# A change to a kernel

A Trainium2 kernel in Tile. Each change is traced through the code before it is run; then its result is given, and at the end why.

## The reference

~~~python
import numpy as np
def setup_inputs():
    return {
        "x": np.random.randn(8192, 8192).astype(np.float32),
    }
def reference(x: np.ndarray) -> np.ndarray:
    return np.var(x, axis=1)
import numpy as _np_drawn
_drawn = setup_inputs
def setup_inputs():
    _np_drawn.random.seed(267945924)
    return _drawn()
~~~

## The kernel

This version passes the check below.

~~~python
from contextlib import ExitStack
import concourse.bass as bass
import concourse.tile as tile
from concourse import mybir
from concourse.masks import make_identity
from concourse._compat import with_exitstack
FP32 = mybir.dt.float32
ACTF = mybir.ActivationFunctionType
ALU = mybir.AluOpType
class Counted:
    def __init__(self, engine, sem):
        self.engine, self.sem, self.n = engine, sem, 0
    def mark(self, ins):
        ins.then_inc(self.sem, 1)
        self.n += 1
        return (self.sem, self.n)
@with_exitstack
def kernel_body(
    ctx: ExitStack,
    tc: tile.TileContext,
    x: bass.AP,
    out: bass.AP,
):
    nc = tc.nc
    P = 128
    n, m = x.shape
    F = nc.vector.BN_STATS_FMAX
    J = 2
    NT = n // (P * J)
    H = m // 2
    SLOTS = 3
    NA = 5120
    x_t = x.rearrange("(t p j) f -> t p (j f)", p=P, j=J)
    out_tj = out.rearrange("(t q) -> t q", q=P * J)
    x_r = x.rearrange("(r p) f -> r p f", p=P)
    out_r = out.rearrange("(r p) -> r p", p=P)
    def sbuf(name, shape):
        return nc.alloc_sbuf_tensor(name, shape, FP32).ap()
    slots = [sbuf(f"slot{i}", [P, J * m]) for i in range(SLOTS)]
    ssq = sbuf("ssq", [P, J, NT])
    means = sbuf("means", [P, J * (SLOTS + 1)])
    mv = [sbuf(f"mv{j}", [P, 33]) for j in range(J)]
    vl = [sbuf(f"vl{j}", [P, P]) for j in range(J)]
    parts = sbuf("parts", [P, 2])
    tmp = sbuf("tmp", [P, 9])
    ident = sbuf("ident", [P, P])
    vs = sbuf("vs", [NT - 1, P, J])
    tail = [2048, 2048, 1024] + [F] * 5 + [F // 2] * 2
    nb = len(tail) - 3
    st = [sbuf("st0", [P, m // F * 6]), sbuf("st1", [P, nb * 6 + 3])]
    pair = nc.alloc_psum_tensor("pair", [P, H], FP32).ap()
    half = sbuf("half", [P, H // 2])
    vp = pair[0 : NT - 1, H - F : H - F + J * P].rearrange("t (j p) -> t j p", j=J)
    stored = nc.alloc_semaphore("stored")
    sem = tc.alloc_semaphore
    V, A, G, T = (Counted(e, sem(f"done_{s}")) for e, s in
                  ((nc.vector, "v"), (nc.scalar, "a"), (nc.gpsimd, "g"), (nc.tensor, "t")))
    landed = [sem(f"landed{i}") for i in range(SLOTS)]
    averaged, gathered = sem("averaged"), sem("gathered")
    sp = nc.sync
    def wait(engine, *marks):
        for s, v in marks:
            engine.wait_ge(s, v)
    def row_sum(acc, src, scale, *marks, junk=None, mark=True):
        wait(nc.vector, *marks)
        w = src.shape[1]
        junk = pair if junk is None else junk
        ins = nc.vector.tensor_tensor_reduce(
            out=junk[:, 0 : w // 2], in0=src[:, 0 : w // 2], in1=src[:, w // 2 : w],
            scale=scale, scalar=0.0, op0=ALU.add, op1=ALU.add, accum_out=acc)
        return V.mark(ins) if mark else ins
    def row_sq(mean, src, acc, *marks):
        wait(nc.scalar, *marks)
        return A.mark(nc.scalar.activation(out=src, in_=src, func=ACTF.Square, bias=mean, scale=-1.0, accum_out=acc))
    def piece(dst, src, *marks):
        wait(sp, *marks)
        s = sem(f"piece{len(pieces)}")
        sp.dma_start(out=dst, in_=src).then_inc(s, 16)
        pieces.append((s, 16))
        return pieces[-1]
    pieces = []
    def rows_of(t):
        return [slots[t % SLOTS][:, j * m : (j + 1) * m] for j in range(J)]
    with tc.tile_critical(no_gpsimd_drain=True):
        wait(nc.gpsimd, G.mark(nc.gpsimd.memset(ident, 0.0)))
        make_identity(nc, ident, nomemset=True)
        nc.gpsimd.memset(st[1][:, nb * 6 : nb * 6 + 1], float(NA))
        for j in range(J):
            nc.gpsimd.memset(mv[j], 0.0)
        nc.gpsimd.memset(ssq[:, :, NT - 1 : NT], 0.0)
        ready = G.mark(nc.gpsimd.memset(tmp, 0.0))
        early = []
        free = [(A.sem, J * (t + 1)) for t in range(NT - 1)]
        for t in range(NT - 2):
            if t >= SLOTS:
                wait(sp, free[t - SLOTS])
            load = sp.dma_start(out=slots[t % SLOTS], in_=x_t[t]).then_inc(landed[t % SLOTS], 16)
            if t < SLOTS:
                early.append(load.ins.name)
        v, a = nc.vector, nc.scalar
        rounds = (NT - 2) // SLOTS
        with v.Fori(0, rounds):
            for s in range(SLOTS):
                for j, row in enumerate(rows_of(s)):
                    c = s * J + j
                    got = [(landed[s], 16)] if j == 0 else []
                    row_sum(means[:, c : c + 1], row, 1.0 / m, *got, mark=False).then_inc(averaged, 1)
                    done = v.drain()
                    if j == 0:
                        done.then_inc(landed[s], -16)
        wait(a, ready)
        a.activation(out=tmp[:, 0:1], in_=ssq[:, 0, NT - 1 : NT], func=ACTF.Square)
        with a.Fori(0, rounds) as i:
            for s in range(SLOTS):
                for j, row in enumerate(rows_of(s)):
                    c = s * J + j
                    a.wait_ge(averaged, 1).then_inc(averaged, -1)
                    a.activation(out=row, in_=row, func=ACTF.Square, bias=means[:, c : c + 1], scale=-1.0,
                                 accum_out=ssq[:, j, bass.ds(i * SLOTS + s, 1)]).then_inc(A.sem, 1)
        A.n = J * (NT - 2)
        t = NT - 2
        whole, rows, c = slots[t % SLOTS], rows_of(t), J * SLOTS
        got = [piece(whole[:, lo:hi], x_t[t, :, lo:hi], *([free[t - SLOTS]] if lo == 0 else []))
               for lo, hi in ((0, m), (m, m + H), (m + H, 2 * m))]
        ok = row_sum(means[:, c : c + 1], rows[0], 1.0 / m, got[0])
        row_sq(means[:, c : c + 1], rows[0], ssq[:, 0, t : t + 1], ok)
        row_sum(parts[:, 0:1], rows[1][:, 0:H], 1.0 / m, got[1], junk=half[:, 0:2048])
        ok = row_sum(parts[:, 1:2], rows[1][:, H:m], 1.0 / m, got[2], ok, junk=pair[:, H // 2 :])
        summed = ok
        wait(a, ok)
        ok = A.mark(a.activation(out=means[:, c + 1 : c + 2], in_=parts[:, 0:1], func=ACTF.Identity,
                                 bias=parts[:, 1:2]))
        all_sq = row_sq(means[:, c + 1 : c + 2], rows[1], ssq[:, 1, t : t + 1], ok)
        r = J * (NT - 1)
        rows = rows_of(NT - 1)
        got = []
        for j, widths in enumerate(([2048] * 4, tail)):
            lo = 0
            for w in widths:
                got.append(((lo, w), piece(rows[j][:, lo : lo + w], x_r[r + j, :, lo : lo + w],
                                           *([free[NT - 1 - SLOTS]] if not got else []))))
                lo += w
        first, second = got[:4], got[4:]
        def bn(j, i, lo, w, *marks):
            wait(nc.vector, *marks)
            return V.mark(nc.vector.bn_stats(out=st[j][:, i * 6 : i * 6 + 6], in_=rows[j][:, lo : lo + w]))
        def variances(j, *marks):
            wait(v, *marks)
            ok = V.mark(v.bn_aggr(out=mv[j][:, 0:2], in_=st[j]))
            wait(v, ok)
            return V.mark(v.transpose(vl[j][:, 0:32], mv[j][:, 1:33]))
        def store(dst, src, *marks):
            wait(sp, *marks)
            return sp.dma_start(out=dst, in_=src).then_inc(stored, 16)
        for i in range(m // F):
            ok = bn(0, i, i * F, F, *([first[i // 4][1]] if i % 4 == 0 else [summed] if i == 1 else [ready] if i == 2 else []))
        k, s2, s3, m_a, d, e, q1, q2, q3 = [tmp[:, i : i + 1] for i in range(9)]
        parts1 = [(rows[1][:, lo : lo + w], ok) for (lo, w), ok in second[:3]]
        ok_k = row_sum(k, parts1[0][0], 1.0 / 2048, parts1[0][1], junk=pair[:, 0:1024])
        sq1 = row_sq(k, parts1[0][0], q1, ok_k)
        lines0 = variances(0, ok)
        wait(nc.tensor, ready, all_sq)
        for j in range(J):
            t_ok = T.mark(nc.tensor.transpose(vp[:, j], ssq[:, j, 0 : NT - 1], ident))
        wait(v, t_ok)
        vs_ok = V.mark(v.tensor_scalar(out=vs.rearrange("t p j -> t j p"), in0=vp, scalar1=1.0 / m, scalar2=None,
                                       op0=ALU.mult))
        ok2 = row_sum(s2, parts1[1][0], 1.0 / NA, parts1[1][1], junk=pair[:, 1024:2048])
        sq2 = row_sq(k, parts1[1][0], q2, ok2)
        ok3 = row_sum(s3, parts1[2][0], 1.0 / NA, parts1[2][1], junk=half)
        sq3 = row_sq(k, parts1[2][0], q3, ok3)
        g = nc.gpsimd
        b = nb * 6
        def small(ins, *marks):
            return G.mark(ins)
        wait(g, ok2)
        ok = small(g.tensor_scalar(out=m_a, in0=k, scalar1=2048.0 / NA, scalar2=0.0, op0=ALU.mult, op1=ALU.add))
        wait(g, ok)
        ok = small(g.tensor_tensor(out=m_a, in0=m_a, in1=s2, op=ALU.add))
        wait(g, ok, ok3)
        ok = small(g.tensor_tensor(out=st[1][:, b + 1 : b + 2], in0=m_a, in1=s3, op=ALU.add))
        wait(g, ok)
        ok = small(g.tensor_tensor(out=d, in0=st[1][:, b + 1 : b + 2], in1=k, op=ALU.subtract))
        wait(g, ok)
        ok = small(g.tensor_tensor(out=e, in0=d, in1=d, op=ALU.mult))
        wait(g, ok)
        ok = small(g.tensor_scalar(out=e, in0=e, scalar1=float(NA), scalar2=0.0, op0=ALU.mult, op1=ALU.add))
        wait(g, ok, sq1)
        ok = small(g.tensor_tensor(out=q1, in0=q1, in1=e, op=ALU.subtract))
        wait(g, ok)
        wait(g, sq2)
        ok = small(g.tensor_tensor(out=q2, in0=q2, in1=q1, op=ALU.add))
        wait(g, ok, sq3)
        g_ok = small(g.tensor_tensor(out=st[1][:, b + 2 : b + 3], in0=q3, in1=q2, op=ALU.add))
        for i, ((lo, w), ok) in enumerate(second[3:]):
            ok = bn(1, i, lo, w, ok, *([g_ok] if i == nb - 1 else []))
        ok = variances(1, ok)
        for b, (eng, copy) in enumerate(((v, v.tensor_copy), (a, a.copy), (g, g.tensor_copy)), 1):
            wait(eng, ok)
            copy(out=vl[1][0:1, b * 32 : b * 32 + 32], in_=vl[1][b * 32 : b * 32 + 1, 0:32]).then_inc(gathered, 1)
        store(out_r[r].rearrange("(b k) -> b k", k=32), vl[0][0::32, 0:32], lines0)
        store(out_tj[0:16], vs[0:16], vs_ok)
        store(out_tj[16 : NT - 1], vs[16 : NT - 1])
        last = store(out_r[r + 1 : r + 2], vl[1][0:1, :], (gathered, 3)).ins.name
    tc.close()
    tc.compile()
    blocks = nc.main_func.blocks
    nc.gpsimd.wait_ge(stored, 64).then_inc(stored, -64)
    inner = next(blk for blk in blocks if any(ins.name == last for ins in blk.instructions))
    leave = next(blk for blk in blocks if "after_critical" in blk.name)
    said = [ins for ins in leave.instructions if ins.engine == sp.engine][:2]
    leave.instructions = [ins for ins in leave.instructions if ins not in said]
    at = [ins.name for ins in inner.instructions].index(last) - 1
    inner.instructions = inner.instructions[:at] + said + inner.instructions[at:]
    loads = []
    for blk in blocks:
        for i in reversed(range(len(blk.instructions))):
            if blk.instructions[i].name in early:
                loads.insert(0, blk.instructions.pop(i))
    entry = blocks[0].instructions
    at = next(i for i, ins in enumerate(entry)
              if ins.engine == sp.engine and isinstance(ins, mybir.InstDrain))
    for i, ins in enumerate(loads):
        entry.insert(at + i, ins)
_INS = ['x']
_OUTS = [((8192,), 'float32')]
def kernel(**inputs):
    import numpy as _np
    import concourse.bacc as _bacc
    import concourse.tile as _tile
    from concourse import mybir as _mybir
    from concourse.bass_utils import run_bass_kernel_spmd as _run
    nc = _bacc.Bacc("TRN2", target_bir_lowering=False, num_devices=1)
    arrays, args = {}, []
    for name in _INS:
        a = _np.ascontiguousarray(inputs[name])
        if a.dtype.kind in "iu":
            a = a.astype(_np.int64)
        arrays[f"in_{name}_dram"] = a
        args.append(nc.dram_tensor(f"in_{name}_dram", a.shape, _mybir.dt.from_np(a.dtype), kind="ExternalInput").ap())
    for i, (shape, dtype) in enumerate(_OUTS):
        dt = _mybir.dt.from_np(_np.dtype(dtype))
        args.append(nc.dram_tensor(f"out_{i}_dram", shape, dt, kind="ExternalOutput").ap())
    with _tile.TileContext(nc) as tc:
        kernel_body(tc, *args)
    r = _run(nc, [arrays], core_ids=[0])
    got = tuple(r.results[0][f"out_{i}_dram"] for i in range(len(_OUTS)))
    return got[0]
~~~

## The check

Each version is built for the chip and then run in the instruction-level simulator with its race detector on. The run must end, and the outputs must be finite and agree with the reference within bounds. A version can fail by a data race, a semaphore race, a deadlock, NaN or inf, wrong values, a read of memory that it has not written, or a refusal by the build. The simulator fills memory that was never written with NaN and refuses most reads of bytes that still belong to an earlier tile. Tile gives a tile its slot at its first write; tiles of one tag take their slots in the order in which the code first writes them, while other ready work may be reordered; a deadlock over slots is found when the kernel is built.

## Change 1, to the kernel above

~~~diff
--- before.py
+++ after.py
@@ -5,6 +5,7 @@
 from concourse.masks import make_identity
 from concourse._compat import with_exitstack
 FP32 = mybir.dt.float32
+BF16 = mybir.dt.bfloat16
 ACTF = mybir.ActivationFunctionType
 ALU = mybir.AluOpType
 class Counted:
@@ -29,28 +30,30 @@
     NT = n // (P * J)
     H = m // 2
     SLOTS = 3
-    NA = 5120
+    K = 1024
     x_t = x.rearrange("(t p j) f -> t p (j f)", p=P, j=J)
     out_tj = out.rearrange("(t q) -> t q", q=P * J)
     x_r = x.rearrange("(r p) f -> r p f", p=P)
     out_r = out.rearrange("(r p) -> r p", p=P)
     def sbuf(name, shape):
         return nc.alloc_sbuf_tensor(name, shape, FP32).ap()
-    slots = [sbuf(f"slot{i}", [P, J * m]) for i in range(SLOTS)]
-    ssq = sbuf("ssq", [P, J, NT])
-    means = sbuf("means", [P, J * (SLOTS + 1)])
-    mv = [sbuf(f"mv{j}", [P, 33]) for j in range(J)]
-    vl = [sbuf(f"vl{j}", [P, P]) for j in range(J)]
-    parts = sbuf("parts", [P, 2])
-    tmp = sbuf("tmp", [P, 9])
+    rows_all = sbuf("rows", [P, SLOTS * J * m])
+    slots = [rows_all[:, i * J * m : (i + 1) * J * m] for i in range(SLOTS)]
+    ssq = sbuf("ssq", [P, J * NT])
+    means = sbuf("means", [P, J * SLOTS])
+    mv, vl = sbuf("mv", [P, 33]), sbuf("vl", [P, P])
+    tmp = sbuf("tmp", [P, 32])
     ident = sbuf("ident", [P, P])
-    vs = sbuf("vs", [NT - 1, P, J])
-    tail = [2048, 2048, 1024] + [F] * 5 + [F // 2] * 2
-    nb = len(tail) - 3
-    st = [sbuf("st0", [P, m // F * 6]), sbuf("st1", [P, nb * 6 + 3])]
-    pair = nc.alloc_psum_tensor("pair", [P, H], FP32).ap()
-    half = sbuf("half", [P, H // 2])
-    vp = pair[0 : NT - 1, H - F : H - F + J * P].rearrange("t (j p) -> t j p", j=J)
+    vs, line = sbuf("vs", [NT - 1, P, J]), sbuf("line", [1, P])
+    tail = [("B", 3 * F), ("A", 2048), ("B", 3 * F), ("A", 1344), ("A", 704), ("B", 384), ("B", 352), ("B", 288)]
+    NA = sum(w for by, w in tail if by == "A")
+    nb = sum(-(-w // F) for by, w in tail if by == "B")
+    st = sbuf("st", [P, nb * 6 + 3])
+    junk_p = nc.alloc_psum_tensor("junk_p", [P, H], FP32).ap()
+    junk_s = nc.alloc_sbuf_tensor("junk_s", [P, H], BF16).ap()
+    turned = junk_p[:, H - F : H]
+    vp = turned[0 : NT - 1, 0 : J * P].rearrange("t (j p) -> t j p", j=J)
+    lp = turned[0:1, J * P : J * P + P]
     stored = nc.alloc_semaphore("stored")
     sem = tc.alloc_semaphore
     V, A, G, T = (Counted(e, sem(f"done_{s}")) for e, s in
@@ -61,17 +64,17 @@
     def wait(engine, *marks):
         for s, v in marks:
             engine.wait_ge(s, v)
-    def row_sum(acc, src, scale, *marks, junk=None, mark=True):
+    def row_sum(acc, src, scale, junk, *marks, mark=True):
         wait(nc.vector, *marks)
         w = src.shape[1]
-        junk = pair if junk is None else junk
         ins = nc.vector.tensor_tensor_reduce(
-            out=junk[:, 0 : w // 2], in0=src[:, 0 : w // 2], in1=src[:, w // 2 : w],
+            out=junk, in0=src[:, 0 : w // 2], in1=src[:, w // 2 : w],
             scale=scale, scalar=0.0, op0=ALU.add, op1=ALU.add, accum_out=acc)
         return V.mark(ins) if mark else ins
-    def row_sq(mean, src, acc, *marks):
+    def row_sq(mean, src, acc, *marks, out=None):
         wait(nc.scalar, *marks)
-        return A.mark(nc.scalar.activation(out=src, in_=src, func=ACTF.Square, bias=mean, scale=-1.0, accum_out=acc))
+        return A.mark(nc.scalar.activation(out=src if out is None else out, in_=src, func=ACTF.Square, bias=mean,
+                                           scale=-1.0, accum_out=acc))
     def piece(dst, src, *marks):
         wait(sp, *marks)
         s = sem(f"piece{len(pieces)}")
@@ -84,10 +87,8 @@
     with tc.tile_critical(no_gpsimd_drain=True):
         wait(nc.gpsimd, G.mark(nc.gpsimd.memset(ident, 0.0)))
         make_identity(nc, ident, nomemset=True)
-        nc.gpsimd.memset(st[1][:, nb * 6 : nb * 6 + 1], float(NA))
-        for j in range(J):
-            nc.gpsimd.memset(mv[j], 0.0)
-        nc.gpsimd.memset(ssq[:, :, NT - 1 : NT], 0.0)
+        nc.gpsimd.memset(st[:, nb * 6 : nb * 6 + 1], float(NA))
+        nc.gpsimd.memset(mv, 0.0)
         ready = G.mark(nc.gpsimd.memset(tmp, 0.0))
         early = []
         free = [(A.sem, J * (t + 1)) for t in range(NT - 1)]
@@ -104,104 +105,120 @@
                 for j, row in enumerate(rows_of(s)):
                     c = s * J + j
                     got = [(landed[s], 16)] if j == 0 else []
-                    row_sum(means[:, c : c + 1], row, 1.0 / m, *got, mark=False).then_inc(averaged, 1)
-                    done = v.drain()
-                    if j == 0:
-                        done.then_inc(landed[s], -16)
+                    junk = junk_s if j else junk_p
+                    row_sum(means[:, c : c + 1], row, 1.0 / m, junk, *got, mark=False).then_inc(averaged, 1)
+                v.drain().then_inc(landed[s], -16)
         wait(a, ready)
-        a.activation(out=tmp[:, 0:1], in_=ssq[:, 0, NT - 1 : NT], func=ACTF.Square)
+        a.activation(out=tmp[:, 31:32], in_=tmp[:, 30:31], func=ACTF.Square)
         with a.Fori(0, rounds) as i:
-            for s in range(SLOTS):
-                for j, row in enumerate(rows_of(s)):
-                    c = s * J + j
-                    a.wait_ge(averaged, 1).then_inc(averaged, -1)
-                    a.activation(out=row, in_=row, func=ACTF.Square, bias=means[:, c : c + 1], scale=-1.0,
-                                 accum_out=ssq[:, j, bass.ds(i * SLOTS + s, 1)]).then_inc(A.sem, 1)
+            with a.Fori(0, J * SLOTS) as c:
+                a.wait_ge(averaged, 1).then_inc(averaged, -1)
+                row = rows_all[:, bass.ds(c * m, m)]
+                a.activation(out=row, in_=row, func=ACTF.Square, bias=means[:, bass.ds(c, 1)], scale=-1.0,
+                             accum_out=ssq[:, bass.ds(i * (J * SLOTS) + c, 1)]).then_inc(A.sem, 1)
         A.n = J * (NT - 2)
+        looped = (A.sem, A.n)
         t = NT - 2
-        whole, rows, c = slots[t % SLOTS], rows_of(t), J * SLOTS
-        got = [piece(whole[:, lo:hi], x_t[t, :, lo:hi], *([free[t - SLOTS]] if lo == 0 else []))
-               for lo, hi in ((0, m), (m, m + H), (m + H, 2 * m))]
-        ok = row_sum(means[:, c : c + 1], rows[0], 1.0 / m, got[0])
-        row_sq(means[:, c : c + 1], rows[0], ssq[:, 0, t : t + 1], ok)
-        row_sum(parts[:, 0:1], rows[1][:, 0:H], 1.0 / m, got[1], junk=half[:, 0:2048])
-        ok = row_sum(parts[:, 1:2], rows[1][:, H:m], 1.0 / m, got[2], ok, junk=pair[:, H // 2 :])
-        summed = ok
-        wait(a, ok)
-        ok = A.mark(a.activation(out=means[:, c + 1 : c + 2], in_=parts[:, 0:1], func=ACTF.Identity,
-                                 bias=parts[:, 1:2]))
-        all_sq = row_sq(means[:, c + 1 : c + 2], rows[1], ssq[:, 1, t : t + 1], ok)
+        part = []
+        for j in range(J):
+            part.append(piece(rows_of(t)[j], x_t[t, :, j * m : (j + 1) * m], *([free[t - SLOTS]] if j == 0 else [])))
         r = J * (NT - 1)
         rows = rows_of(NT - 1)
-        got = []
-        for j, widths in enumerate(([2048] * 4, tail)):
+        third, last_row = [], []
+        for j, (widths, got) in enumerate((([H, H], third), ([w for _, w in tail], last_row))):
             lo = 0
             for w in widths:
-                got.append(((lo, w), piece(rows[j][:, lo : lo + w], x_r[r + j, :, lo : lo + w],
-                                           *([free[NT - 1 - SLOTS]] if not got else []))))
+                ok = piece(rows[j][:, lo : lo + w], x_r[r + j, :, lo : lo + w],
+                           *([free[NT - 1 - SLOTS]] if not third else []))
+                got.append((rows[j][:, lo : lo + w], ok))
                 lo += w
-        first, second = got[:4], got[4:]
-        def bn(j, i, lo, w, *marks):
-            wait(nc.vector, *marks)
-            return V.mark(nc.vector.bn_stats(out=st[j][:, i * 6 : i * 6 + 6], in_=rows[j][:, lo : lo + w]))
-        def variances(j, *marks):
-            wait(v, *marks)
-            ok = V.mark(v.bn_aggr(out=mv[j][:, 0:2], in_=st[j]))
-            wait(v, ok)
-            return V.mark(v.transpose(vl[j][:, 0:32], mv[j][:, 1:33]))
+        g = nc.gpsimd
+        cols = iter(range(30))
+        def col():
+            i = next(cols)
+            return tmp[:, i : i + 1]
+        def small(*marks, two=None, **args):
+            wait(g, *marks)
+            return G.mark(g.tensor_tensor(**args) if two is None else g.tensor_scalar(scalar2=two, **args))
+        def excess(k, w, rest, n, *marks, mean=None):
+            d, e = col(), col()
+            if mean is None:
+                ok = small(*marks, out=d, in0=k, scalar1=w / n - 1.0, two=rest, op0=ALU.mult, op1=ALU.add)
+            else:
+                ok = small(*marks, out=d, in0=mean, in1=k, op=ALU.subtract)
+            return e, small(ok, out=e, in0=d, scalar1=float(n), two=d, op0=ALU.mult, op1=ALU.mult)
+        junks = [[junk[:, 0 : K // 2], junk[:, K // 2 : H]] for junk in (junk_p, junk_s)]
+        spare = rows_of(NT - 3)
+        for j, row in enumerate(rows_of(t)):
+            k, rest = col(), col()
+            c = J * t + j
+            k_ok = row_sum(k, row[:, 0:K], 1.0 / K, junks[j][0], part[j])
+            r_ok = row_sum(rest, row[:, K:m], 1.0 / m, junks[j][1])
+            summed = r_ok
+            q = col()
+            q_ok = row_sq(k, row, q, k_ok, *([looped] if j == 0 else []), out=spare[j])
+            first_sq = q_ok if j == 0 else first_sq
+            e, ok = excess(k, K, rest, m, r_ok)
+            full = small(ok, q_ok, out=ssq[:, c : c + 1], in0=q, in1=e, op=ALU.subtract)
+        k, rest, qa, qb, sm = [col() for _ in range(5)]
+        k_ok = row_sum(k, third[0][0], 2.0 / m, junk_p[:, 0 : H // 2], third[0][1], summed)
+        qa_ok = row_sq(k, third[0][0], qa, k_ok)
+        r_ok = row_sum(rest, third[1][0], 1.0 / m, junk_s[:, 0 : H // 2], third[1][1])
+        qb_ok = row_sq(k, third[1][0], qb, third[1][1], first_sq, out=spare[0][:, 0:H])
+        e, ok = excess(k, H, rest, m, r_ok)
+        ok = small(ok, qa_ok, out=sm, in0=qa, in1=e, op=ALU.subtract)
+        line_ok = small(ok, qb_ok, out=ssq[:, r : r + 1], in0=qb, in1=sm, op=ALU.add)
+        wait(nc.tensor, ready, full)
+        for j in range(J):
+            t_ok = T.mark(nc.tensor.transpose(vp[:, j], ssq[:, j : r : J], ident))
+        wait(nc.tensor, line_ok)
+        l_ok = T.mark(nc.tensor.transpose(lp, ssq[:, r : r + 1], ident))
+        spare = iter((None, spare[0][:, H : H + 1344], spare[0][:, H + 1344 : H + 2048]))
+        i, k, part_ok, mean = 0, None, [], st[:, nb * 6 + 1 : nb * 6 + 2]
+        spots = iter((junk_p[:, H // 2 : H // 2 + 1024], junk_s[:, H // 2 : H // 2 + 672],
+                      junk_s[:, H // 2 + 672 : H // 2 + 672 + 352]))
+        for n_piece, ((by, w), (src, got)) in enumerate(zip(tail, last_row)):
+            if by == "A":
+                acc, q = col(), col()
+                ok = row_sum(acc, src, 1.0 / (w if k is None else NA), next(spots), got)
+                if k is None:
+                    k, k_w, k_ok = acc, w, ok
+                part_ok.append((acc, ok, q, row_sq(k, src, q, k_ok if k is acc else got, out=next(spare))))
+            else:
+                for at in range(0, w, F):
+                    final = n_piece == len(tail) - 1
+                    wait(v, *([got] if at == 0 else []), *([g_ok] if final else []))
+                    ok = V.mark(v.bn_stats(out=st[:, i * 6 : i * 6 + 6], in_=src[:, at : min(at + F, w)]))
+                    i += 1
+            if n_piece == 1:
+                wait(v, t_ok)
+                vs_ok = V.mark(v.tensor_scalar(out=vs.rearrange("t p j -> t j p"), in0=vp, scalar1=1.0 / m,
+                                               scalar2=None, op0=ALU.mult))
+            if len(part_ok) == 3 and by == "A":
+                (_, ok1, q1, q1_ok), (s2, ok2, q2, q2_ok), (s3, ok3, q3, q3_ok) = part_ok
+                sm, sm2 = col(), col()
+                g_ok = small(ok2, out=sm, in0=k, scalar1=k_w / NA, two=s2, op0=ALU.mult, op1=ALU.add)
+                g_ok = small(g_ok, ok3, out=mean, in0=sm, in1=s3, op=ALU.add)
+                e, g_ok = excess(k, None, None, NA, g_ok, mean=mean)
+                g_ok = small(g_ok, q1_ok, out=q1, in0=q1, in1=e, op=ALU.subtract)
+                g_ok = small(g_ok, q2_ok, out=sm2, in0=q2, in1=q1, op=ALU.add)
+                g_ok = small(g_ok, q3_ok, out=st[:, nb * 6 + 2 : nb * 6 + 3], in0=q3, in1=sm2, op=ALU.add)
+        wait(a, l_ok)
+        row_ok = A.mark(a.activation(out=line, in_=lp, func=ACTF.Copy, scale=1.0 / m))
+        wait(v, ok)
+        ok = V.mark(v.bn_aggr(out=mv[:, 0:2], in_=st))
+        wait(v, ok)
+        ok = V.mark(v.transpose(vl[:, 0:32], mv[:, 1:33]))
+        for b, (eng, copy) in enumerate(((v, v.tensor_copy), (a, a.copy), (g, g.tensor_copy)), 1):
+            wait(eng, ok)
+            copy(out=vl[0:1, b * 32 : b * 32 + 32], in_=vl[b * 32 : b * 32 + 1, 0:32]).then_inc(gathered, 1)
         def store(dst, src, *marks):
             wait(sp, *marks)
             return sp.dma_start(out=dst, in_=src).then_inc(stored, 16)
-        for i in range(m // F):
-            ok = bn(0, i, i * F, F, *([first[i // 4][1]] if i % 4 == 0 else [summed] if i == 1 else [ready] if i == 2 else []))
-        k, s2, s3, m_a, d, e, q1, q2, q3 = [tmp[:, i : i + 1] for i in range(9)]
-        parts1 = [(rows[1][:, lo : lo + w], ok) for (lo, w), ok in second[:3]]
-        ok_k = row_sum(k, parts1[0][0], 1.0 / 2048, parts1[0][1], junk=pair[:, 0:1024])
-        sq1 = row_sq(k, parts1[0][0], q1, ok_k)
-        lines0 = variances(0, ok)
-        wait(nc.tensor, ready, all_sq)
-        for j in range(J):
-            t_ok = T.mark(nc.tensor.transpose(vp[:, j], ssq[:, j, 0 : NT - 1], ident))
-        wait(v, t_ok)
-        vs_ok = V.mark(v.tensor_scalar(out=vs.rearrange("t p j -> t j p"), in0=vp, scalar1=1.0 / m, scalar2=None,
-                                       op0=ALU.mult))
-        ok2 = row_sum(s2, parts1[1][0], 1.0 / NA, parts1[1][1], junk=pair[:, 1024:2048])
-        sq2 = row_sq(k, parts1[1][0], q2, ok2)
-        ok3 = row_sum(s3, parts1[2][0], 1.0 / NA, parts1[2][1], junk=half)
-        sq3 = row_sq(k, parts1[2][0], q3, ok3)
-        g = nc.gpsimd
-        b = nb * 6
-        def small(ins, *marks):
-            return G.mark(ins)
-        wait(g, ok2)
-        ok = small(g.tensor_scalar(out=m_a, in0=k, scalar1=2048.0 / NA, scalar2=0.0, op0=ALU.mult, op1=ALU.add))
-        wait(g, ok)
-        ok = small(g.tensor_tensor(out=m_a, in0=m_a, in1=s2, op=ALU.add))
-        wait(g, ok, ok3)
-        ok = small(g.tensor_tensor(out=st[1][:, b + 1 : b + 2], in0=m_a, in1=s3, op=ALU.add))
-        wait(g, ok)
-        ok = small(g.tensor_tensor(out=d, in0=st[1][:, b + 1 : b + 2], in1=k, op=ALU.subtract))
-        wait(g, ok)
-        ok = small(g.tensor_tensor(out=e, in0=d, in1=d, op=ALU.mult))
-        wait(g, ok)
-        ok = small(g.tensor_scalar(out=e, in0=e, scalar1=float(NA), scalar2=0.0, op0=ALU.mult, op1=ALU.add))
-        wait(g, ok, sq1)
-        ok = small(g.tensor_tensor(out=q1, in0=q1, in1=e, op=ALU.subtract))
-        wait(g, ok)
-        wait(g, sq2)
-        ok = small(g.tensor_tensor(out=q2, in0=q2, in1=q1, op=ALU.add))
-        wait(g, ok, sq3)
-        g_ok = small(g.tensor_tensor(out=st[1][:, b + 2 : b + 3], in0=q3, in1=q2, op=ALU.add))
-        for i, ((lo, w), ok) in enumerate(second[3:]):
-            ok = bn(1, i, lo, w, ok, *([g_ok] if i == nb - 1 else []))
-        ok = variances(1, ok)
-        for b, (eng, copy) in enumerate(((v, v.tensor_copy), (a, a.copy), (g, g.tensor_copy)), 1):
-            wait(eng, ok)
-            copy(out=vl[1][0:1, b * 32 : b * 32 + 32], in_=vl[1][b * 32 : b * 32 + 1, 0:32]).then_inc(gathered, 1)
-        store(out_r[r].rearrange("(b k) -> b k", k=32), vl[0][0::32, 0:32], lines0)
         store(out_tj[0:16], vs[0:16], vs_ok)
         store(out_tj[16 : NT - 1], vs[16 : NT - 1])
-        last = store(out_r[r + 1 : r + 2], vl[1][0:1, :], (gathered, 3)).ins.name
+        store(out_r[r : r + 1], line, row_ok)
+        last = store(out_r[r + 1 : r + 2], vl[0:1, :], (gathered, 3)).ins.name
     tc.close()
     tc.compile()
     blocks = nc.main_func.blocks
~~~

### Trace

1. Hunks in order.
 - BF16 is added. NA becomes a sum over the tail and K=1024.
 - The three slots become views of one `rows_all`. `ssq` is flat [P,64], `means` has 6 columns and `tmp` 32. There is one `mv`/`vl`/`st`, plus a new `line`.
 - Junk becomes PSUM `junk_p` (8 banks) and SBUF bf16 `junk_s`. `turned` is its last 512 columns, with `vp` and `lp` inside.
 - `row_sum` takes junk positionally and `row_sq` gains `out`.
 - The Vector loop alternates junks, with one drain per slot clearing `landed[s]`. The Scalar loop is nested with register offsets.
 - The tail is rewritten: blocks 30, row 62 and row 63, with the small arithmetic on GpSimd.
 - There are four stores, and row 62 now leaves through `line`.

2. Space in bytes per partition: 196608 rows + 256 + 24 + 132 + 512 + 128 + 512 + 1024 + 512 + 228 (`st`, 57 floats) + 8192 = 208128. The Trainium skill's SBUF page gives about 208 KiB usable, 212992 bytes. The old total was about 208520, so this one is slightly smaller. PSUM is 16 KiB, all eight banks, as before.

3. Tail widths: 1536+2048+1536+1344+704+384+352+288 = 8192. A parts: 2048+1344+704 = 4096 = NA. B parts give 3+3+1+1+1 = 9 = nb, and `i` ends at 9. `bn_stats` widths never exceed 512.

4. Vector loop, trip 0: wait landed[0]≥16, sum row 0 into `junk_p`, sum row 1 into `junk_s`, drain with -16. The next slot writes `junk_p` after that drain, so the removed inner drain guarded only a junk that is no longer shared. Each sum writes a different `means` column. Trip 1 rewrites means[0] only after load 3, which waited for A≥2, so Scalar has finished with it.

5. Can the moved -16 collide with the next load's +16? Load 3 waits for Scalar's square of row 1, which needs that row's `averaged` increment but not the drain. The clear and the new increment are therefore unordered. The only waiter on landed[s] is Vector, whose next wait follows its own drain. The value it sees is 16-16 plus the new arrivals, and 16 still needs all of them. No foreign increment can satisfy the wait. `averaged` already mixes an unordered increment and decrement in this way.

6. Scalar nested loop: c runs 0..5 with row offset c*8192, at most 40960+8192 = 49152, the exact width. The column is i*6+c: first trip 0, middle i=5,c=3 gives 33 (t=16,j=1), last 59. This matches J*t+j. 60 increments match A.n. Register-offset `in_` and bias are new; the old code had only a register-offset accumulator. No printed line forbids them.

7. Block 30: slot 0 waits free[27]=56. Block 31: slot 1 waits free[28]=58. Spare is slot 2, and `looped`=60 covers its last square. Only j=0 names that wait, but j=1 follows on the same queue. Vector's `rest` sum reads `row` while the square writes elsewhere, so nobody writes under it.

8. Vector's direct wait on `ready` is gone, yet it writes `tmp` and later reads `mv` and `st`. The order is ready → Scalar's `wait(a, ready)` → A≥56 → SP → DMA → part[0] → Vector. That chain closes it.

9. Junk widths in block 30: 512 for K and 3584 for 7168, matching `junks`. Row 62 uses 2048 in each junk, and `summed` orders the overwrite. Tail spots are 1024, 672 and 352, the halves of the A widths, all in areas whose writers precede `summed`. Only the sums' discarded outputs are bf16; the accumulators are fp32 columns of `tmp`. The Trainium skill describes VectorE compute as fp32 inside, and the 16-bit writes land in SBUF, not PSUM.

10. Algebra: d = k*(w/n-1)+rest is mean-k, and e = n*d*d. Block 30 uses q-e. Row 62 uses qb+(qa-e), with k scaled by 2/m over 4096 elements. Row 63 has mean = k/2+s2+s3 and M2 = q1-e+q2+q3. All agree with variance times count.

11. Columns of `tmp`: 10 for block 30, 7 for row 62, 6+2+2 for row 63, total 27 of 30. Columns 30 and 31 serve the warm-up activation and lie inside the memset.

12. Scalar outputs: qa is in place after k_ok. qb goes to spare[0][0:4096] after `first_sq`. The first A part is in place after its own sum. The next two use 4096..5440 and 5440..6144 of spare[0], disjoint from qb. Their bias k is already waited for.

13. Transposes: `ssq[:, j:62:2]` has 31 columns, fitting vp's 31 partitions. `full` comes from GpSimd after r_ok of j=1, so Vector's earlier write across bank 7 is complete. Vector's later PSUM junk is banks 0-3 and then 4-5. Data in bank 7 is written before each read: vp by t_ok, lp by l_ok.

14. Does bank 7 itself stay exclusive? PE writes lp after `line_ok`, while Vector reads vp after `t_ok` only. Both touch quadrant 0 of bank 7, at columns 256-383 and 0-255. No semaphore orders these two, nor Scalar's lp read against Vector's vp read. The Trainium skill's PSUM page counts collisions by bank × quadrant. By elapsed time the lp transpose follows qb, on row 62's second half. Vector must still take 1 MiB of row 63 after a 0.75 MiB piece and sum it before reading vp. Scalar reads lp only after its last two squares. Bytes are disjoint and overlap looks unlikely, but this stays an open risk.

15. Deadlock: Vector at t_ok needs `full`, which needs squares whose k_ok came earlier. Scalar at l_ok needs line_ok, built only on earlier work. The last bn waits g_ok, which needs q3_ok, and its `got` is independent. No cycle.

16. End: transpose gives variances on vl rows 0,32,64,96; three copies raise `gathered` to 3. `line` is [1,128] for row 62. Stores are 4×16 = 64, matching the final wait.

17. Weighing: values, slots and waits close. The riskiest new access is bank 7 shared by lp and vp; disjoint columns and `wait(v, t_ok)` keep the data right, while bank exclusivity rests on timing. A bank-level conflict report is the main alternative, then a builder refusal of register-offset operands. A pass is the forecast, with moderate confidence.

Verdict before the run: it passes the check (chance of passing: 62 in 100).

### Result

The version failed with a data race.

~~~text
PsumBankConflict: PSUM bank conflict (core 0): PE WRITE(junk_p) and the earlier DVE READ(junk_p) both use PSUM bank 7, partitions 0-31, and nothing orders them: the earlier instruction is DVE instruction #138 and engine PE is only synchronized with DVE instructions through #132.
Prior Instruction I-233 : DVE TensorScalarPtr wait:S[done_t]>=2 out=[dt.float32@vs_set:[[256, 31], [1, 2], [2, 128]]] in=[dt.float32@junk_p_set+3584:[[4096, 31], [1, 256]], 0.0001220703125] op0=AluOpType.mult reverse0=False op1=AluOpType.bypass reverse1=False apply_transpose=False is_tensor_scalar_addr=False is_scalar_tensor_tensor=False is_tensor_tensor_scan=False negate_second_output=False  update:S[done_v]++1
Current Instruction I-223 :  PE Matmult wait:S[done_g]>=12 out=[dt.float32@junk_p_set+3840:[[4096, 1], [1, 128]]] in=[dt.float32@ident_set:[[128, 128], [1, 128]], dt.float32@ssq_set+62:[[64, 128], [1, 1]]] start_tensor_calc=True stop_tensor_calc=True is_transpose=True tile_size=(128, 32) tile_position=(0, 0)  update:S[done_t]++1
~~~

## Trying a fix

Step 14 found this: DVE I-233 reads `vp` at +3584 and PE I-223 writes `lp` at +3840, both bank 7, quadrant 0. PE knows DVE only through #132, not #138. Moving `lp` to idle bank 6 also separates Scalar's `lp` read from the `vp` read.

~~~diff
--- before.py
+++ after.py
@@ -54,5 +54,5 @@
     turned = junk_p[:, H - F : H]
     vp = turned[0 : NT - 1, 0 : J * P].rearrange("t (j p) -> t j p", j=J)
-    lp = turned[0:1, J * P : J * P + P]
+    lp = junk_p[0:1, H - 2 * F : H - 2 * F + P]
     stored = nc.alloc_semaphore("stored")
     sem = tc.alloc_semaphore
~~~

`lp` becomes columns 3072 to 3199, bank 6. Its last Vector writer is block 30's j=0 `rest` sum, which `line_ok` follows. Row 62's junk ends at column 2048 and the tail's at 3072, so neither enters bank 6. No wait, count or allocation changes. The remaining risk is a second fault in the end phase that this stop hid; a pass is likely. Chance of passing: 88 in 100.

The patched version passed the check.

The run confirms that the check passes with `lp` moved to bank 6; the patched version was not run on a chip. The patch cures the fault: PE's `lp` write and Vector's `vp` read no longer share a bank. It adds no wait and gives up no part of the change. The other place to mend is the order: issue the `lp` transpose after a PE wait on `vs_ok`.

## Why change 1 failed

The rule is the Trainium skill's, on its PSUM page: a TensorE write and a VectorE read on one bank and quadrant at once raise `PSUM_COLLISION`, disjoint columns included, with wrong read data likely. A run on a chip meets the fault only if the two overlap in time.

Before the change, `vp` was the only output of a TensorE transpose, and Vector read it only after PE's last transpose.

The trace in hindsight. Step 14 found the pair exactly: "No semaphore orders these two". It then argued from elapsed time that the `lp` transpose would come well before the `vp` read, and left the matter "an open risk". The message calls the Vector read the earlier instruction, so the run took the opposite order to the expected one. The assumption left unchecked was that an unlikely overlap would satisfy a check that asks for ordering.

Step 17 repeats the slip with "bank exclusivity rests on timing" and still ranks a pass first. Disjoint columns and `wait(v, t_ok)` do not answer a rule kept per bank and quadrant, and in an overlap they do not "keep the data right", as that step says.

Step 14's second pair, Scalar's `lp` read against Vector's `vp` read, was unordered in the same bank too, though the message does not name it. The patched version separates that pair as well. The recounted totals of steps 2, 3, 6 and 11 hold.

To carry over. When a change lets two of TensorE, VectorE and ScalarE access one PSUM bank in the same 32-partition quadrant, reads included, look for a chain of waits that orders the two accesses, whichever comes first. Accesses to different banks or different quadrants need no such order. Disjoint columns or a long expected time gap do not order accesses to one bank and quadrant.
